# A change to a kernel

A Trainium2 kernel in Tile. Each change is traced through the code before it is run; then its result is given, and at the end why.

## The inputs

From the reference program:

~~~python
D_MODEL = 1024
BATCH = 1
SEQ = 512
DEPTH = 2
N_META = 16
BLOCK = 128
WINDOW = 128
ATT_HEADS = 8
ATT_KV_HEADS = 2
HEAD_DIM = 64
SSM_HEADS = 16
SSM_HEAD_DIM = 64
SSM_INNER = SSM_HEADS * SSM_HEAD_DIM
SSM_GROUPS = 2
SSM_STATE = 64
SSM_CONV = 4
CONF_DIM = D_MODEL
CONF_KERNEL = 31
D_FF = 4 * D_MODEL
EPS = 1e-6
LN_EPS = 1e-5
Q_W = ATT_HEADS * HEAD_DIM
KV_W = ATT_KV_HEADS * HEAD_DIM
BC_W = SSM_GROUPS * SSM_STATE
XBC_W = SSM_INNER + 2 * BC_W
S_Q = Q_W
S_K = S_Q + KV_W
S_V = S_K + KV_W
S_Z = S_V + SSM_INNER
S_XBC = S_Z + XBC_W
IN_W = S_XBC + SSM_HEADS
MIX_W = Q_W + SSM_INNER
N_EVEN = (DEPTH + 1) // 2
N_ODD = DEPTH // 2
FRONT_PAD = BLOCK - N_META
kernel_name = "hybrid_swa_ssd_conformer_trunk"
~~~

The reference program's inputs, by name, type and shape:

~~~text
x: float32 [1, 512, 1024]
meta_tokens: float32 [16, 1024]
mix_norm_even: float32 [1, 1024]
w_in: float32 [1, 1024, 3088]
ssm_conv_w: float32 [1, 4, 1280]
ssm_conv_b: float32 [1, 1280]
dt_bias: float32 [1, 16]
a_log: float32 [1, 16]
d_skip: float32 [1, 16]
ssm_norm_w: float32 [1, 1024]
q_norm: float32 [1, 64]
k_norm: float32 [1, 64]
sinks: float32 [1, 8]
w_out: float32 [1, 1536, 1024]
mix_norm_odd: float32 [1, 1024]
pw1_w: float32 [1, 1024, 2048]
pw1_b: float32 [1, 2048]
dw_w: float32 [1, 31, 1024]
dw_b: float32 [1, 1024]
ln_g: float32 [1, 1024]
ln_b: float32 [1, 1024]
pw2_w: float32 [1, 1024, 1024]
pw2_b: float32 [1, 1024]
mlp_norm: float32 [2, 1024]
w_up: float32 [2, 1024, 4096]
w_down: float32 [2, 4096, 1024]
~~~

## The kernel

This version passes the check below. Parts that the changes do not touch are left out, as marked.

~~~python
from collections import deque
from contextlib import ExitStack
import numpy as np
import concourse.bass as bass
import concourse.tile as tile
from concourse import mybir
from concourse._compat import with_exitstack
F32 = mybir.dt.float32
F32R = mybir.dt.float32r
BF16 = mybir.dt.bfloat16
AF = mybir.ActivationFunctionType
ALU = mybir.AluOpType
AX = mybir.AxisListType
D = 1024
KT = 8
NM = 16
SEQ = 512
T = SEQ + NM
DFF = 4096
HD = 64
TAPS = 31
NEG = -1e30
STREAM = ((0, 272), (272, 256))
BLOCKS = ((0, 1, 2), (3, 4))
def blk(c):
    return (0, NM) if c == 0 else (NM + 128 * (c - 1), 128)
_V = {}
# ... lines 28 to 33 left out
NV = _n
W_B, W_C, W_K, W_VV, W_Q, W_X, W_Z = 0, 1, 2, 3, 4, 8, 16
TABLE = {AF.Sqrt: 1, AF.Exp: 2, AF.Silu: 3, AF.Ln: 4, AF.Sigmoid: 5}
SEM = 70.0
LATE = 600.0
class Op:
    __slots__ = ("ways", "out", "inp", "lat", "late", "table", "dep")
    def __init__(self, ways, out, inp, lat=0.0, late=0.0, table=0):
        self.ways, self.out, self.inp, self.lat, self.late, self.table, self.dep = ways, out, inp, lat, late, table, 0.0
class Sched:
    def __init__(self):
# ... lines 45 to 51 left out
        self.done = set()
# ... lines 53 to 55 left out
        self.log = []
    def part(self, ap):
        t = ap.tensor
        m = self.mem.get(t.name)
        if m is None:
            n = 1
            for x in t.shape[1:]:
                n *= x
            m = self.mem[t.name] = (np.zeros((2, 4, n)), [0.0])
        pat = ap.ap
        n = m[0].shape[2]
        ps = pat[0][0] or n
        p0, f0 = divmod(ap.offset, ps)
        q0, q1 = p0 // 32, (p0 + pat[0][1] + 31) // 32
        a = m[0][:, q0:q1, f0:]
        st = a.strides
        return np.lib.stride_tricks.as_strided(a, a.shape[:2] + tuple(x[1] for x in pat[1:]),
                                               st[:2] + tuple(8 * x[0] for x in pat[1:])), m[1]
    def depend(self, op):
        d = 0.0
        pe = op.ways[0][0] == "P"
        for ap in op.inp:
            d = max(d, self.part(ap)[0][0].max() + SEM)
        for ap in op.out:
            v, last = self.part(ap)
            d = max(d, last[0], v[1].max() + SEM)
            if not (pe or (op.ways[0][0] == "V" and ap.space == bass.MemoryType.PSUM)):
                d = max(d, v[0].max() + SEM)
        op.dep = d
    def start(self, op, way):
        e, ns, _, port = way[:4]
        t = max(op.dep, self.free[e])
        if port and e in "VG":
            t = max(t, self.port["G" if e == "V" else "V"])
        if e == "A" and op.table and op.table != self.table:
            ns += 1283
        return t, t + ns
# ... lines 93 to 115 left out
    def take(self, pool, shape, dtype, tag, bufs, name):
        slots = self.slots.setdefault((id(pool), tag), [])
        if len(slots) < bufs:
            slots.append([None, 0.0, f"{tag}_{len(slots)}", 0])
            slot = slots[-1]
        else:
            free = [x for x in slots if x[0] is None]
            if not free:
                return None
            slot = min(free, key=lambda x: x[1])
        t = pool.tile(list(shape), dtype, tag=slot[2], bufs=1, name=name)
        slot[0], slot[3] = t.tensor.name, 0
        n = 1
        for x in shape[1:]:
            n *= x
        self.mem[slot[0]] = (np.zeros((2, 4, n)), [slot[1]])
        self.home[slot[0]] = slot
        return t
    def drop(self, *tiles):
        for t in tiles:
            name = t.tensor.name
            slot = self.home.pop(name)
            slot[:2] = None, float(self.mem.pop(name)[0].max()) + SEM
    def spawn(self, gen, prio, name):
        self.threads.append([gen, prio, None, None, 0, name])
    def step(self):
# ... lines 142 to 186 left out
    def run(self, until):
        while not until():
            self.step()
@with_exitstack
def trunk(ctx: ExitStack, tc: tile.TileContext, h0, vecs, cmat, atab, atab0, w_in, w_dt, w_out,
          w_up, w_dn, w_p1, w_p2, out):
    nc = tc.nc
    S = Sched()
    spawn, drop = S.spawn, S.drop
    uid = [0]
    def nm(p):
        uid[0] += 1
        return f"{p}{uid[0]}"
    def cols(ap):
        n = 1
        for x in ap.shape[1:]:
            n *= x
        return n
    sb = lambda ap: ap.space != bass.MemoryType.PSUM
    aps = lambda *xs: [x for x in xs if isinstance(x, bass.AP)]
    def TT(o, a, b, op, pool=False):
        n = cols(o)
        ways = [("V", 1.04 * n + 145, lambda: nc.vector.tensor_tensor(o, a, b, op=op), sb(a) and sb(b))]
        if pool:
            ways.append(("G", 2.17 * n + 170, lambda: nc.gpsimd.tensor_tensor(o, a, b, op=op), True))
        return Op(ways, [o], [a, b])
    def STT(o, a, s, b, op0, op1):
        return Op([("V", 1.04 * cols(o) + (145 if isinstance(s, float) else 206),
                    lambda: nc.vector.scalar_tensor_tensor(o, a, s, b, op0=op0, op1=op1), sb(a) and sb(b))],
                  [o], aps(a, s, b))
    def TS(o, a, s1, s2, op0, op1=None):
        kw = {} if op1 is None else {"op1": op1}
        fast = sb(o) and sb(a)
        return Op([("V", 0.52 * cols(o) + 210 if fast else 1.04 * cols(o) + 165,
                    lambda: nc.vector.tensor_scalar(o, a, s1, s2, op0=op0, **kw), fast)], [o], aps(a, s1, s2))
    def VEC(ns, fn, o, *inp, port=False):
        return Op([("V", ns, fn, port)], o if isinstance(o, list) else [o], list(inp))
    def ACT(o, a, f, scale=None, bias=None, accum=None):
        kw = {k: v for k, v in (("scale", scale), ("bias", bias), ("accum_out", accum)) if v is not None}
        ns = 0.836 * cols(o) + 192 + (95 if aps(scale, bias) else 0) + (200 if accum is not None else 0)
        return Op([("A", ns, lambda: nc.scalar.activation(o, a, f, **kw), False)], aps(o, accum), aps(a, scale, bias),
                  table=TABLE.get(f, 0))
    def CP(o, a):
        return Op([("A", 0.836 * cols(o) + 192, lambda: nc.scalar.copy(o, a), False)], [o], [a])
    def VCP(o, a):
        return Op([("V", 1.04 * cols(o) + 150, lambda: nc.vector.tensor_copy(o, a), sb(o) and sb(a))], [o], [a])
    def GCP(o, a):
        return Op([("G", 1.1 * cols(o) + 170, lambda: nc.gpsimd.tensor_copy(o, a), True)], [o], [a])
    def DMA(o, a, kb):
        return Op([("S", kb * 5.2, lambda: nc.sync.dma_start(o, a), False)], aps(o) if sb(o) and o.tensor.name in S.mem else [],
                  [a] if a.tensor.name in S.mem else [])
    def load(o, a, kb):
        S.part(o)
        return DMA(o, a, kb)
    def MM(ms, late=0.0):
        ns = 0.0
        for o, l, r, *_ in ms:
            n = cols(r)
            if r.dtype == F32R:
                ns += max(60.0, 0.4397 * n + 5.6)
            else:
                ns += max(214.0, 1.76 * n + 12) * (0.55 if l.shape[0] <= 64 or cols(l) <= 64 else 1.0)
        def go():
            for o, l, r, st, sp in ms:
                nc.tensor.matmul(o, lhsT=l, rhs=r, start=st, stop=sp)
        return Op([("P", ns, go, False)], [m[0] for m in ms], [x for m in ms for x in m[1:3]], lat=190.0, late=late)
    def TR(ts, late=LATE):
        def go():
            for o, a, i in ts:
                nc.tensor.transpose(o, a, i)
        return Op([("P", 100.0 * len(ts), go, False)], [t[0] for t in ts], [t[1] for t in ts], lat=190.0, late=late)
    def BM(*ms):
        return MM(ms, LATE)
    def take(pool, shape, dtype, tag, bufs, name=None):
        name = nm(name or tag)
        return lambda: S.take(pool, shape, dtype, tag, bufs, name)
    const = ctx.enter_context(tc.tile_pool(name="const", bufs=1))
    keep = ctx.enter_context(tc.tile_pool(name="keep", bufs=1))
    tmp = ctx.enter_context(tc.tile_pool(name="tmp", bufs=1))
    ps = ctx.enter_context(tc.tile_pool(name="ps", bufs=1, space=bass.MemoryType.PSUM))
    BANKS = {"mm": 3, "bg": 3, "at": 2}
    def bank(tag, name):
        return take(ps, [128, 512], F32, tag, BANKS[tag], name)
    wide = [0]
    def pmm(name):
        def f():
            t = bank("mm", name)()
            if t is None and sum(x[3] for x in S.slots.get((id(ps), "bg"), ()) if x[0]) < wide[0]:
                t = bank("bg", name)()
                if t is not None:
                    S.home[t.tensor.name][3] = 1
            return t
        return f
    wm = ctx.enter_context(tc.tile_pool(name="wm", bufs=1, side="right"))
    mx = ExitStack()
    mp = mx.enter_context(tc.tile_pool(name="mp", bufs=1, side="right"))
    mtx = ExitStack()
    mt = mtx.enter_context(tc.tile_pool(name="mt", bufs=1, side="right"))
    m1x = ExitStack()
    m1 = m1x.enter_context(tc.tile_pool(name="m1", bufs=1))
    SIZE = {"wm": 4, "wp": 8}
    POOLS = {"wm": (wm, 4, 4, 4)}
    vec = const.tile([128, NV], F32, name="vec")
    cm = const.tile([128, 650], F32, name="cm")
    ident, mle, mgt, ones = cm[:, 0:128], cm[:, 128:256], cm[:, 256:384], cm[:, 384:512]
    heads, pair, mean = cm[:, 512:520], cm[:, 520:522], cm[:, 522:650]
    def V(name, i=0, n=1):
        return vec[:, _V[name] + i:_V[name] + i + n]
    plan = []
# ... lines 296 to 301 left out
    turn = deque(["wm"])
    def expect(srcs, tot, lead=0, cut=0):
        def pieces(src, k, end):
            while k < end:
                pool = turn[0]
                turn.rotate(-1)
                m = min(SIZE[pool], tot - k)
                plan.append((pool, src[:, k:k + m], m))
                k += m
            return k
        ks = [pieces(src, 0, cut) for src in srcs[:lead]]
        for src, k in zip(srcs, ks):
            pieces(src, k, tot)
        for src in srcs[lead:]:
            pieces(src, 0, tot)
# ... lines 317 to 331 left out
    def th_cast():
        i = 0
        while True:
            yield lambda: i in raws or (over and i >= len(plan))
            if i not in raws:
                return
            pool, _, n = plan[i]
            p, nraw, nsplit, w = POOLS[pool]
            hi = yield take(p, [128, w, 128], F32R, "hi", nsplit, "wh")
            yield CP(hi[:, :n], raws[i][:, :n])
            his[i] = hi
            i += 1
# ... lines 344 to 361 left out
    at_piece = [0]
    def piece():
        i = at_piece[0]
        at_piece[0] += 1
        yield lambda: i in ready
        hi, lo = ready.pop(i)
        return hi, lo, plan[i][2]
    def done_with(hi, lo):
        drop(hi, lo)
        used[0] += 1
    def products(p, pc, k0, ks, tot, x, w0=0, when=None):
        hi, lo, _ = pc
        xh, xl, c0, w = x
        for k in ks:
            if when is not None:
                yield lambda: when(k)
            yield MM([(p[:, :w], hi[:, k - k0], xh[:, k - w0, c0:c0 + w], k == 0, False),
                      (p[:, :w], hi[:, k - k0], xl[:, k - w0, c0:c0 + w], False, False)])
        for k in ks:
            yield MM([(p[:, :w], lo[:, k - k0], xh[:, k - w0, c0:c0 + w], False, k == tot - 1)])
    def dense(name, nts, tot, xs, evac, lead=0, cut=0, when=None):
        nts = list(nts)
        held = []
        for part in range(2 if lead else 0):
            for i, n in enumerate(nts[:lead]):
                if part == 0:
                    bs = []
                    for _ in xs:
                        bs.append((yield pmm(name)))
                    held.append((n, bs, []))
                n, bs, pcs = held[i]
                k = sum(pc[1][2] for pc in pcs)
                new = []
                while k < (cut if part == 0 else tot):
                    new.append((k, (yield from piece())))
                    k += new[-1][1][2]
                pcs += new
                for s, x in enumerate(xs):
                    for k0, pc in pcs:
                        a, b = (k0, min(k0 + pc[2], cut)) if part == 0 else (max(k0, cut), k0 + pc[2])
                        if a < b:
                            yield from products(bs[s], pc, k0, range(a, b), tot, x, 0, when and when[s])
                if part:
                    for _, pc in pcs:
                        done_with(*pc[:2])
                    for s in range(len(xs)):
                        spawn(evac(n, s, bs[s]), 1, name + "ev")
        for n in nts[lead:]:
            pcs = []
            for s, x in enumerate(xs):
                p = yield pmm(name)
                k, i = 0, 0
                while k < tot:
                    if s == 0:
                        pcs.append((yield from piece()))
                    pc = pcs[i]
                    yield from products(p, pc, k, range(k, k + pc[2]), tot, x, 0, when and when[s])
                    if s == len(xs) - 1:
                        done_with(*pc[:2])
                    k += pc[2]
                    i += 1
                spawn(evac(n, s, p), 1, name + "ev")
    def small(shape, tag, bufs=1):
        return tmp.tile(shape, F32, tag=tag, bufs=bufs, name=nm(tag))
    def rsqrt(r, t, v):
        yield ACT(t, v, AF.Sqrt)
        yield VEC(6.2 * cols(r) + 150, lambda: nc.vector.reciprocal(r, t), r, t)
        yield TT(t, r, r, ALU.mult)
        yield TT(t, t, v, ALU.mult)
        yield TS(t, t, -0.5, 1.5, ALU.mult, ALU.add)
        yield TT(r, r, t, ALU.mult)
    rb = [keep.tile([128, 272], F32, name=f"rb{s}") for s in range(2)]
    acc = [keep.tile([128, 272], F32, name=f"acc{s}") for s in range(2)]
    def row_norm(s, a, blocks, eps, key, stay=False):
        nb = len(blocks)
        b0 = blk(blocks[0])[0]
# ... lines 438 to 454 left out
    done = S.done
    def par(gens, prio, name):
        left = [0]
        def run(g):
            yield from g
            left[0] -= 1
        for g in gens:
            left[0] += 1
            spawn(run(g), prio, name)
        yield lambda: left[0] == 0
    def after(*names):
        return lambda: all(n in done for n in names)
    def sumsq(a, x, first, begun, pool=False, at=None):
        n = x.shape[-1]
        if first:
            yield ACT(a[:, :n], x, AF.Square)
            begun.append(1)
        else:
            q = at if at is not None else (yield take(tmp, [128, 272], F32, "sqh", 3))
            yield ACT(q[:, :n], x, AF.Square)
            yield lambda: begun
            yield TT(a[:, :n], a[:, :n], q[:, :n], ALU.add, pool)
            if at is None:
                drop(q)
    def K(tag, dtype, name):
        return take(keep, [128, 8, 272], dtype, tag, 1, name)
    hin = [K(f"kl{s}", F32, f"hin{s}")() for s in range(2)]
    xc = [K(f"kh{s}", F32, f"xc{s}")() for s in range(2)]
    sz = [None, None]
    xh = [mp.tile([128, 8, 272], F32R, name=f"xh{s}") for s in range(2)]
    xl = [mp.tile([128, 8, 272], F32R, name=f"xl{s}") for s in range(2)]
# ... lines 486 to 488 left out
        def one_(k):
            g = V("g_mix", k)
            hk = hin[s][:, k, :n]
            yield after(f"hin{s}{k}")
            yield ACT(xh[s][:, k, :n], hk, AF.Copy, scale=g)
            yield STT(xl[s][:, k, :n], hk, g, xh[s][:, k, :n].bitcast(F32), ALU.mult, ALU.subtract)
            entered[s].add(k)
        yield from par([one_(k) for k in range(8)], 2 * s, "enter")
# ... lines 497 to 499 left out
    rtok = mp.tile([128, 5], F32, name="rtok")
    def th_norm(s):
        n = STREAM[s][1]
        begun = []
        def one_(k):
            yield after(f"hin{s}{k}")
            yield from sumsq(acc[s], hin[s][:, k, :n], k == 0, begun)
        yield from par([one_(k) for k in range(8)], 1 + 2 * s, "norm")
        done.add(f"sq{s}")
        r = yield from row_norm(s, acc[s], BLOCKS[s], 1e-6, f"in{s}")
        done.add(f"rb{s}")
        yield VCP(rtok[:, BLOCKS[s][0]:BLOCKS[s][-1] + 1], r)
        done.add(f"rtok{s}")
    expa = const.tile([128, 16], F32, name="expa")
    dthl = m1.tile([128, 8, 32], F32R, name="dthl")
    mk = lambda name, w=16, dt=F32: mp.tile([128, 5, w], dt, name=name)
    dt, adt, ea, ew, dec = mk("dt"), mk("adt"), mk("ea"), mk("ew"), mk("dec", 8)
    adth, adtl = mk("adth", 16, F32R), mk("adtl", 16, F32R)
    mgtr = mp.tile([128, 128], F32R, name="mgtr")
    def scr(name):
        return take(m1, [128, T + 3], F32, "scr", 3, name)
    def scq(name, i, dtype=F32):
        return take(m1, [128, T], dtype, f"scq{i}", 1, name)
    def th_dt():
# ... lines 524 to 540 left out
        sml = lambda t, w=16: m1.tile([128, 5, w], F32, name=t)
# ... lines 542 to 554 left out
        yield ACT(e, e, AF.Exp, scale=-1.0)
# ... lines 556 to 577 left out
    bc = mp.tile([128, 2, T], F32, name="bc")
    kf = mp.tile([128, T], F32, name="kf")
    qf = mp.tile([128, 4, T], F32, name="qf")
    oh = mp.tile([128, 4, T], F32R, name="oh")
    ol = mp.tile([128, 4, T], F32R, name="ol")
    vtok = mp.tile([128, 5, 128], F32, name="vtok")
    def ev_in(n, ps_):
        yield after("rb0", "rb1")
        def scaled(d):
            for s in range(2):
                c0, w = STREAM[s]
                yield TT(d[:, c0:c0 + w], ps_[s][:, :w], rb[s][:, :w], ALU.mult)
                drop(ps_[s])
# ... lines 591 to 624 left out
    ORDER = [0, 1, *range(W_X, W_X + 4), *range(2, 8), *range(W_X + 4, W_X + 8), *range(16, 24)]
# ... lines 626 to 640 left out
    vspread = mt.tile([128, 4, 128], F32, name="vspread")
# ... lines 642 to 660 left out
    qns = mp.tile([128, 1], F32, name="qns")
    nsink = mp.tile([128, 8], F32, name="nsink")
    at = mp.tile([128, 8, 288], BF16, name="at")
    at0 = mp.tile([16, 8, 16], F32, name="at0")
# ... lines 665 to 683 left out
            def spread_back(i):
                q = yield bank("at", "qk_b")
                for c in BLOCKS[s]:
                    t0, w = blk(c)
                    yield BM(*((q[64 * j:64 * j + 64, t0 - c0:t0 - c0 + w], r[0:w, c, 2 * i + j:2 * i + j + 1].to_broadcast([w, 64]),
                                ident[0:w, 0:w], True, True) for j in range(2)))
                d = (kf if i == 0 else qf[:, i - 1])[:, c0:c0 + n]
                yield STT(d, d, V("kn") if i == 0 else qns, q[:, :n], ALU.mult, ALU.mult)
                drop(q)
# ... lines 693 to 696 left out
    def o_out(p, g, c):
        t0, w = blk(c)
        q0 = 64 * g
        pv = p[q0:q0 + 64, 0:4 * w].rearrange("p (i q) -> p i q", i=4)
        yield CP(oh[q0:q0 + 64, :, t0:t0 + w], pv)
        yield TT(ol[q0:q0 + 64, :, t0:t0 + w], pv, oh[q0:q0 + 64, :, t0:t0 + w].bitcast(F32), ALU.subtract)
    def att0():
# ... lines 704 to 708 left out
        s = mt.tile([16, 8, 16], F32, name="a0s")
        m = mt.tile([16, 8], F32, name="a0m")
        e = mt.tile([16, 8], F32, name="a0e")
        d = mt.tile([16, 8], F32, name="a0d")
# ... lines 713 to 727 left out
        pt = mt.tile([16, 128], F32, name="a0p")
# ... lines 729 to 737 left out
    def att(c):
        t0, w = blk(c)
        nk = 144 if c == 1 else 272
        m0, n0, parts = (128, 0, (c,)) if c == 1 else (0, 16, (c - 1, c))
# ... lines 742 to 744 left out
        else:
            kc = mt.tile([128, 272], F32, tag="kc", bufs=1, name=nm("kc"))
# ... lines 747 to 755 left out
        m, e, d = ([mt.tile([128, 4], F32, tag=f"{tg}{g}", bufs=2, name=nm(tg)) for g in range(2)] for tg in ("am", "ae", "ad"))
        tab = lambda hh: at[:, hh, 144:288] if c == 1 else at[:, hh, 0:272]
        def ttr(p, g, i):
            return VEC(1.04 * nk + 230, lambda: nc.vector.tensor_tensor_reduce(
                Sx[g][:, i, :nk], p[:, :nk], tab(4 * g + i), 1.0, -1e30, op0=ALU.add, op1=ALU.max,
                accum_out=m[g][:, i:i + 1]), [Sx[g][:, i, :nk], m[g][:, i:i + 1]], p[:, :nk], tab(4 * g + i))
# ... lines 762 to 770 left out
        pm = mt.tile([128, 8, 16], F32, tag="pm", bufs=1, name=nm("pm"))
        def softmax(g):
# ... lines 773 to 779 left out
            yield VEC(150, lambda: nc.vector.reciprocal(d[g], d[g]), d[g], d[g])
            def scale(i):
                x = Sx[g][:, i, n0:n1]
                o = TS(x, x, d[g][:, i:i + 1], None, ALU.mult)
                o.ways += ACT(x, x, AF.Copy, scale=d[g][:, i:i + 1]).ways
                yield o
            def scale_m():
                yield TT(pm[:, 4 * g:4 * g + 4], Sx[g][:, :, m0:m0 + 16], d[g].unsqueeze(2).to_broadcast([128, 4, 16]), ALU.mult)
# ... lines 788 to 791 left out
        pmt = mt.tile([128, 128], F32, tag="pmt", bufs=1, name=nm("pmt"))
# ... lines 793 to 795 left out
        for j, vb in enumerate(parts):
            pts = [None, None]
            def turned(g):
                p = yield bank("at", "att_b")
                k0 = n0 + 128 * j
                yield TR([(p[:, i * 128:i * 128 + 128], Sx[g][:, i, k0:k0 + 128], ident) for i in range(4)])
                pts[g] = yield take(mt, [128, 512], F32, f"pt{g}", 1, "pt")
                yield CP(pts[g], p)
                drop(p)
# ... lines 805 to 816 left out
    def th_att():
        yield after("tables")
        spawn(att0(), 3, "att")
        for c in range(1, 5):
            if c == 3:
                yield after("qk1", "att2", "ssd2")
            spawn(att(c), 2, "att")
            yield after(f"soft{c}")
    state = mp.tile([128, 512], F32, name="state")
    def ssd(c):
        s = 0 if c < 3 else 1
        t0, w = blk(c)
        y0 = t0 - STREAM[s][0]
# ... lines 830 to 849 left out
        def inputs(g):
            yield after(f"x{g}")
            xdt[g] = yield take(mt, [128, 8, 64], F32, f"xdt{g}", 1, "xdt")
            q = yield bank("bg", "ssd_c")
            yield TR([(q[:w, k * 128:k * 128 + 128], xc[s][:, 4 * g + k, y0:y0 + w], ident) for k in range(4)])
            yield TT(xdt[g][:w], q[:w].rearrange("p (h d) -> p h d", h=8), bcast(dt, g), ALU.mult)
            drop(q)
            if c < 4:
                xw[g] = yield take(mt, [128, 8, 64], F32, f"xw{g}", 1, "xw")
                yield TT(xw[g][:w], xdt[g][:w], bcast(ew, g), ALU.mult, True)
# ... lines 860 to 885 left out
        def outcome(g):
            wt = [None, None]
            def decays(q4):
                h4 = 8 * g + 4 * q4
                wt[q4] = yield take(mt, [128, 4, 128], F32, "wt", 2, "wt")
                R = []
                for j, ad in enumerate((adth, adtl)):
                    R.append((yield take(mt, [128, 4, 128], F32R, f"R{j}", 1, "R")))
                    o = TT(R[j][:w, :, :w], mle[:w, :w].unsqueeze(1).to_broadcast([w, 4, w]),
                           ad.bitcast(F32)[:w, c, h4:h4 + 4].unsqueeze(2).to_broadcast([w, 4, w]), ALU.mult, True)
                    o.ways[1] = (o.ways[1][0], 1.7 * 4 * w + 170, *o.ways[1][2:])
                    yield o
                q = yield bank("bg", "ssd_d")
                pv = q[:w].rearrange("p (h l) -> p h l", h=4)[:, :, :w]
                yield BM(*((pv, mgtr[:w, :w], R[j][:w, :, :w], j == 0, j == 1) for j in range(2)))
                drop(*R)
                yield ACT(pv, pv, AF.Exp)
                yield TT(wt[q4][:w, :, :w], pv, cbm[:w, g, :w].unsqueeze(1).to_broadcast([w, 4, w]), ALU.mult)
                drop(q)
            yield from par([decays(0), decays(1)], 2, "ssd")
            q = yield bank("bg", "ssd_e")
            if c:
                yf = y[g].rearrange("p h d -> p (h d)")
                yield BM(*((q[:, k * 128:k * 128 + w], yf[:w, k * 128:k * 128 + 128], ident[:w, :w], k == 0, False)
                           for k in range(4)))
                drop(y[g])
            for k in range(4):
                yield BM(*((q[64 * j:64 * j + 64, k * 128:k * 128 + w], xdt[g][:w, 2 * k + j],
                            wt[k // 2][:w, 2 * k % 4 + j, :w], c == 0 and k == 0, k == 3) for j in range(2)))
            drop(*wt, xdt[g])
            for k in range(4):
                x = xc[s][:, 4 * g + k, y0:y0 + w]
                yield STT(x, x, V("dskip", 4 * g + k), q[:, k * 128:k * 128 + w], ALU.mult, ALU.add)
            drop(q)
        yield from par([outcome(0), outcome(1)], 2, "ssd")
        drop(cbm)
        done.add(f"ssd{c}")
    normed = [set(), set()]
    sh, sl = xh, xl
    def ssd_norm(s):
        c0, n = STREAM[s]
        y = xc[s]
        nb = len(BLOCKS[s])
        a = []
        for g in range(2):
            a.append((yield take(tmp, [128, 272], F32, "sqa", 2)))
        begun = [[], []]
        def gated(k):
            yk = y[:, k, :n]
            yield after(f"z{s}{k // 4}")
            yield TT(yk, yk, sz[s][:, k, :n], ALU.mult, True)
            yield from sumsq(a[k // 4], yk, k % 4 == 0, begun[k // 4], True)
        yield from par([gated(k) for k in range(8)], 1, "ssd_norm")
        p = yield bank("bg", "sn_a")
        yield BM(*((p[:, g * nb + i:g * nb + i + 1], a[g][:, blk(c)[0] - c0:blk(c)[0] - c0 + 128], ones[:, 0:1], True, True)
                   for g in range(2) for i, c in enumerate(BLOCKS[s])))
        v = small([128, 16], "rs_vsn")[:, :2 * nb]
        yield TS(v, p[:, :2 * nb], 1.0 / 512, 1e-6, ALU.mult, ALU.add)
        drop(p, *a)
        r, t = (small([128, 16], x)[:, :2 * nb] for x in ("rs_rsn", "rs_tsn"))
        yield from rsqrt(r, t, v)
        for g in range(2):
            p = yield bank("bg", "sn_b")
            yield BM(*((p[:, blk(c)[0] - c0:blk(c)[0] - c0 + blk(c)[1]],
                        r[0:blk(c)[1], g * nb + i:g * nb + i + 1].to_broadcast([blk(c)[1], 128]),
                        ident[0:blk(c)[1], 0:blk(c)[1]], True, True) for i, c in enumerate(BLOCKS[s])))
            yield after("in")
            def split_(k):
                yk = y[:, k, :n]
                yield STT(yk, yk, V("ssmn", k), p[:, :n], ALU.mult, ALU.mult)
                yield CP(sh[s][:, k, :n], yk)
                yield TT(sl[s][:, k, :n], yk, sh[s][:, k, :n].bitcast(F32), ALU.subtract, True)
                normed[s].add(k)
            yield from par([split_(k) for k in range(4 * g, 4 * g + 4)], 1, "ssd_norm")
            drop(p)
        done.add(f"norm{s}")
    def th_ssd():
        for c in range(5):
            if c == 3:
                yield after("norm0")
            spawn(ssd(c), 2, "ssd")
            yield after(f"state{c}")
    def th_ssd_norm():
        for s in range(2):
            yield after(*(f"ssd{c}" for c in BLOCKS[s]))
            yield from ssd_norm(s)
    def tables():
        yield lambda: len(conv4) > 1
        for hh in range(8):
            raw = yield scr("atr")
            yield load(raw[:, :288], atab[:, hh], 144)
            yield CP(at[:, hh], raw[:, :288])
            drop(raw)
        yield load(at0, atab0, 8)
        done.add("tables")
    def load_h(s, k, n):
        c0, w = STREAM[s]
        yield load(hin[s][:, k:k + n, :w], h0[:, k:k + n, c0:c0 + w], 0.5 * n * w)
        for j in range(k, k + n):
            done.add(f"hin{s}{j}")
    def load_const():
        yield load(vec[:, 8:], vecs[:, 8:], 220)
        yield load(cm, cmat, 325)
        spawn(th_const(), 2, "const")
    def th_const():
        yield ACT(expa, V("alog", 0, 16), AF.Exp)
        yield TS(qns, V("qn"), HD ** -0.5, None, ALU.mult)
        yield TS(nsink, V("sink", 0, 8), -1.0, None, ALU.mult)
        done.add("const")
    def th_dtw():
        raw = yield scr("dtw")
        d = raw[:, :128].rearrange("p (k h) -> p k h", k=8)
        yield load(d, w_dt, 64)
        yield CP(dthl[:, :, 0:16], d)
        yield TT(dthl[:, :, 16:32], d, dthl[:, :, 0:16].bitcast(F32), ALU.subtract)
        drop(raw)
        done.add("dtw")
    def run_th(g, name):
        spawn(g, 2, name)
        yield lambda: True
    def pause(name):
        yield lambda: not any(th[5] == name for th in S.threads)
    def prep(cnt, s, xh_, xl_, g, key, blocks, eps=1e-6):
        def f(k, c0, n, p, other):
            xo = c0 - STREAM[s][0] if key != "fn" else 0
            hk = h[0][:, k, c0:c0 + n]
            gk = V(g, k)
            x, y = xh_[:, k, xo:xo + n], xl_[:, k, xo:xo + n]
            hp = p[:, :n]
            yield other(hp)
            yield ACT(x, hp, AF.Copy, scale=gk)
            yield STT(y, hp, gk, x.bitcast(F32), ALU.mult, ALU.subtract)
            cnt.add(k)
            yield CP(hk, hp)
            yield from sumsq(acc[s][:, xo:xo + n], hp, k == 0, begun, False, p[:, 256:512] if n == 256 else None)
            drop(p)
            cnt.add(("sq", k))
            if len(cnt) == 16:
                spawn(stats(), 0, "stats")
        begun = []
        def stats():
            c0 = blk(blocks[0])[0] - (STREAM[s][0] if key != "fn" else blk(blocks[0])[0])
            yield from row_norm(s, acc[s][:, c0:], blocks, eps, f"{key}{s}")
            done.add(f"{key}{s}")
        return f
    h = [None]
    lt = [None]
    KHr = [None, None]
    KLr = [None, None]
    def next_inputs(s):
        drop(xc[s], sz[s])
        KHr[s] = yield K(f"kh{s}", F32R, f"nh{s}")
        KLr[s] = yield K(f"kl{s}", F32R, f"nl{s}")
    cnts = {}
    def has(key):
        return lambda k: k in cnts.setdefault(key, set())
    def out_proj(s, pr, nlead):
        post = [None]
        c0, w = STREAM[s]
        def ev(n, p):
            hk = yield take(lt[0], [128, 272], F32, "ut", 2)
            yield load(hk[:, :w], h0[:, n, c0:c0 + w], 0.5 * w)
            yield lambda: n in go
            yield from post[0](n, c0, w, p, lambda u: TT(u, u, hk[:, :w], ALU.add))
            drop(hk)
        go = set()
        X = ((oh, ol, c0, w), (sh[s], sl[s], 0, w))
        def part(p, pc, k):
            for a, b, x, w0, when in ((k, min(4, k + pc[2]), X[0], 0, None),
                                      (max(4, k), k + pc[2], X[1], 4, lambda k: k - 4 in normed[s])):
                if a < b:
                    yield from products(p, pc, k, range(a, b), 12, x, w0, when)
            done_with(*pc[:2])
        lead = []
        for n in range(nlead):
            p = yield pmm(f"out{s}")
            lead.append(p)
            spawn(ev(n, p), 1, f"out{s}ev")
            pc = yield from piece()
            yield from part(p, pc, 0)
        yield after(f"norm{s}")
        yield from next_inputs(s)
        post[0] = pr(s)
        for n in range(8):
            if n < nlead:
                p, k = lead[n], 4
            else:
                p, k = (yield pmm(f"out{s}")), 0
                spawn(ev(n, p), 1, f"out{s}ev")
            while k < 12:
                pc = yield from piece()
                yield from part(p, pc, k)
                k += pc[2]
            go.add(n)
    def mlp(layer, q, streams, lead=0, cut=4, dlead=0, dcut=6):
        name = f"up{layer}{q}" + "".join("AB"[t[0]] for t in streams)
        up = [set() for _ in streams]
        def ev_up(n, i, p):
            s, _, _, xo, w, _, key, ah, al, _ = streams[i]
            j = n - 8 * q
            yield after(key)
            u = p[:, :w]
            yield STT(u, u, 0.0, rb[s][:, :w], ALU.max, ALU.mult)
            yield ACT(u, u, AF.Square)
            yield CP(ah[:, j, :w], u)
            yield TT(al[:, j, :w], u, ah[:, j, :w].bitcast(F32), ALU.subtract)
            drop(p)
            up[i].add(j)
        def ev_dn(n, i, p):
            s, _, _, _, w, c0, _, _, _, post = streams[i]
            yield from post(n, c0, w, p)
        yield from dense(name, range(8 * q, 8 * q + 8), 8, [t[1:5] for t in streams], ev_up, lead, cut,
                         [has(t[6]) for t in streams])
        yield from dense(name.replace("up", "dn"), range(8), 8, [(t[7], t[8], 0, t[4]) for t in streams], ev_dn,
                         dlead, dcut, [(lambda k, u=u: k in u) for u in up])
    def add_h(n, c0, w, p):
        hn = h[0][:, n, c0:c0 + w]
        yield TT(hn, p[:, :w], hn, ALU.add)
        drop(p)
    def add_and(post):
        def f(n, c0, w, p):
            yield from post(n, c0, w, p, lambda u: TT(u, u, h[0][:, n, c0:c0 + w], ALU.add))
        return f
    def plan_mlp(layer, q, lead=0, cut=4, dlead=0, dcut=6):
        expect([w_up[layer, n] for n in range(8 * q, 8 * q + 8)], 8, lead, cut)
        expect([w_dn[layer, n, :, 8 * q:8 * q + 8] for n in range(8)], 8, dlead, dcut)
    NQ = 4
    def main():
        expect([w_in[n] for n in ORDER], 8)
        expect([w_out[n] for n in range(8)], 12, 3, 4)
        plan_mlp(0, 0, 2, 4, 2, 4)
        plan_mlp(0, 1, 0, 0, 2, 4)
        extra.update({0: [load_h(0, 0, 1)], 1: [load_h(0, 1, 1), load_h(0, 2, 2)], 2: [load_h(0, 4, 2), load_h(0, 6, 2)],
                      4: [load_h(1, 0, 2), load_h(1, 2, 2), load_h(1, 4, 2), load_h(1, 6, 2), load_const()],
                      5: [run_th(th_dtw(), "dtw")], 8: [run_th(tables(), "tables")]})
        for s in range(2):
            spawn(th_enter(s), 2 * s, f"enter{s}")
            spawn(th_norm(s), 1 + 2 * s, f"norm{s}")
        spawn(th_dt(), 2, "dt")
        spawn(th_silu(), 2, "silu")
        spawn(th_qk_norm(), 2, "qk")
        spawn(th_ssd(), 2, "ssd")
        spawn(th_ssd_norm(), 1, "ssd_norm")
        X = [(xh[s], xl[s], 0, STREAM[s][1]) for s in range(2)]
        lead = []
        for n in range(2):
            p = yield bank("mm", "in")
# ... lines 1133 to 1144 left out
        for n in ORDER[2:]:
            b, pcs = [], []
            for s in range(2):
                p = yield bank("mm", "in")
                b.append(p)
                for i, k in enumerate((0, 4)):
                    if s == 0:
                        pcs.append((yield from piece()))
                    yield from products(p, pcs[i], k, range(k, k + 4), 8, X[s])
                    if s:
                        done_with(*pcs[i][:2])
            spawn(ev_in(n, b), 1, "inev")
        done.add("in")
        yield after("att0", "att2", "qk1")
        for x in ("inev", "qk", "silu", "dt"):
            yield from pause(x)
        m1x.close()
        hp = ctx.enter_context(tc.tile_pool(name="hp", bufs=1))
        h[0] = hp.tile([128, 8, T], F32, name="h")
        lt[0] = ctx.enter_context(tc.tile_pool(name="lt", bufs=1))
        cn = [cnts.setdefault(f"nx{s}", set()) for s in range(2)]
        pr = lambda s: prep(cn[s], s, KHr[s], KLr[s], "g_mlp0", "nx", BLOCKS[s])
        yield from out_proj(0, pr, 3)
        A = [(0, KHr[0], KLr[0], 0, STREAM[0][1], STREAM[0][0], "nx0"), None]
        a0 = (xh[0], xl[0])
        yield from mlp(0, 0, [(*A[0], *a0, add_h)], 2, 4, 2, 4)
        yield from mlp(0, 1, [(*A[0], *a0, add_h)], 0, 0, 2, 4)
        yield after("norm1", "att4")
        for x in ("ssd", "att", "ssd_norm"):
            yield from pause(x)
        mtx.close()
        wp = ctx.enter_context(tc.tile_pool(name="wp", bufs=1))
        POOLS["wp"] = (wp, 3, 3, 8)
        turn.clear()
        turn.extend(["wp"] * 3 + ["wm"] * 2)
        expect([w_out[n] for n in range(8)], 12)
        plan_mlp(0, 2, 0, 0, 2)
        plan_mlp(0, 3, 0, 0, 2)
        expect([w_p1[n] for n in range(16)], 8, 4, 6)
        for q in range(NQ):
            plan_mlp(0, q, 0, 0, 2)
        expect([w_p1[n] for n in range(16)], 8, 4, 6)
        expect([w_p2[n] for n in range(8)], 8)
        for q in range(NQ):
            plan_mlp(1, q, 4 if q == 0 else 0, 6, 2)
        expect([w_p2[n] for n in range(8)], 8)
        for q in range(4):
            plan_mlp(1, q, 4 if q == 0 else 0, 6, 2)
        over.append(True)
        wide[0] = 1
        yield from out_proj(1, pr, 0)
        A[1] = (1, KHr[1], KLr[1], 0, STREAM[1][1], STREAM[1][0], "nx1")
        yield from pause("dn01Aev")
        yield from pause("out1ev")
        mx.close()
        lp = ctx.enter_context(tc.tile_pool(name="lp", bufs=1))
        AH = [[lp.tile([128, 8, 272], F32R, name=f"a{'hl'[j]}{s}") for j in range(2)] for s in range(2)]
        U = lp.tile([128, 8, TAPS - 1 + T], F32, name="U")
        Y = lp.tile([128, 8, T], F32, name="Y")
        yield Op([("G", 400, lambda: nc.gpsimd.memset(U[:, :, 0:TAPS - 1], 0.0), True)], [U[:, :, 0:TAPS - 1]], [])
        cc = [cnts.setdefault(f"cn{s}", set()) for s in range(2)]
        prc = [add_and(prep(cc[s], s, KHr[s], KLr[s], "g_odd", "cn", BLOCKS[s])) for s in range(2)]
        hasU = [set(), set()]
        def th_conv(s):
            c0 = NM if s == 0 else STREAM[s][0]
            n = 256
            for k4 in (0, 4):
# ... lines 1212 to 1226 left out
                done.add(f"conv{s}{k4}")
        def pw1(s, lead):
            c0, n = STREAM[s]
            sgs = {}
            def ev(i, _, p):
                yield after(f"cn{s}")
                t = p[:, :n]
                yield TT(t, t, rb[s][:, :n], ALU.mult)
                k = i // 2
                if i % 2 == 0:
                    sg = yield take(lp, [128, 272], F32, "sg", 2)
                    yield ACT(sg[:, :n], t, AF.Sigmoid, bias=V("pb1", 8 + k))
                    drop(p)
                    sgs[k] = sg
                else:
                    yield lambda: k in sgs
                    yield STT(U[:, k, TAPS - 1 + c0:TAPS - 1 + c0 + n], t, V("pb1", k), sgs[k][:, :n],
                              ALU.add, ALU.mult)
                    drop(p, sgs[k])
                    hasU[s].add(k)
            yield from dense(f"pw1{s}", range(16), 8, [(KHr[s], KLr[s], 0, n)], ev, lead, 6, [has(f"cn{s}")])
        def th_ln(s, dh, dl, guard):
# ... lines 1249 to 1256 left out
            halves = []
            def places(p, *at):
                halves[:] = [p[:, i:i + n] for i in at]
            def place():
                return lambda: [halves.pop()] if halves else None
# ... lines 1262 to 1266 left out
            def centred(k):
                yield TT(yk(k), yk(k), p[:, :n], ALU.subtract)
                if k:
                    u, = yield place()
                    yield from sumsq(a, yk(k), False, begun, False, u)
                    halves.append(u)
                else:
                    yield from sumsq(a, yk(k), True, begun)
# ... lines 1275 to 1282 left out
            def split_(k):
                u, = yield place()
                yield STT(yk(k), yk(k), V("lng", k), r[:, :n], ALU.mult, ALU.mult)
                yield ACT(u, yk(k), AF.Silu, bias=V("lnb", k))
                yield CP(dh[:, k, :n], u)
                yield TT(dl[:, k, :n], u, dh[:, k, :n].bitcast(F32), ALU.subtract)
                halves.append(u)
                cnts.setdefault(f"ln{s}", set()).add(k)
            yield from par([split_(k) for k in range(8)], 1, "ln_")
            drop(r, q)
        def pw2(s, dh, dl, post):
            c0 = NM if s == 0 else STREAM[s][0]
            def ev(n, _, p):
                yield from post(n, c0, 256, p, lambda u: STT(u, u, V("pb2", n), h[0][:, n, c0:c0 + 256], ALU.add, ALU.add))
            yield from dense(f"pw2{s}", range(8), 8, [(dh, dl, 0, 256)], ev, 0, 0, [has(f"ln{s}")])
            done.add(f"pw2{s}")
# ... lines 1299 to 1313 left out
        F = [(s, KHr[1 - s], KLr[1 - s], 0, 256, (NM, STREAM[1][0])[s], f"fn{s}") for s in range(2)]
        def fin(n, c0, w, p):
            o = yield take(lt[0], [128, 272], F32, "ut", 2)
            yield TT(o[:, :w], p[:, :w], h[0][:, n, c0:c0 + w], ALU.add)
            drop(p)
            yield DMA(out[n * 128:n * 128 + 128, c0 - NM:c0 - NM + w], o[:, :w], 128)
            drop(o)
# ... lines 1321 to 1335 left out
def _tiles(w):
    K, N = w.shape
    return w.reshape(K // 128, 128, N // 128, 128).transpose(2, 1, 0, 3)
# ... lines 1339 to 1361 left out
def kernel(**inputs):
# ... lines 1363 to 1368 left out
    h0 = np.concatenate([a["meta_tokens"], a["x"][0]], axis=0)
    h0 = h0.T.reshape(8, 128, T).transpose(1, 0, 2)
    col = lambda v: v.reshape(-1, 128).T
    rep = lambda v: np.broadcast_to(v[None], (128, v.shape[0]))
    parts = {
# ... lines 1374 to 1377 left out
        "qn": np.tile(a["q_norm"][0], 2)[:, None], "kn": np.tile(a["k_norm"][0], 2)[:, None],
# ... lines 1379 to 1390 left out
    w_out = _tiles(np.concatenate([wo[:512][heads], wo[512:]], axis=0))
# ... lines 1392 to 1398 left out
    for name, v in (("h0", h0), ("vecs", vecs), ("cmat", cm), ("atab", tab), ("atab0", tab0), ("w_in", w_in),
# ... lines 1400 to 1402 left out
        args.append(nc.dram_tensor(f"in_{name}", v.shape, mybir.dt.from_np(v.dtype), kind="ExternalInput").ap())
    o = nc.dram_tensor("out_t", (D, SEQ), F32, kind="ExternalOutput").ap()
# ... lines 1405 to 1409 left out
~~~

## The check

Each version is built for the chip and then run in the instruction-level simulator with its race detector on. The run must end, and the outputs must be finite and agree with the reference within bounds. A version can fail by a data race, a semaphore race, a deadlock, NaN or inf, wrong values, a read of memory that it has not written, or a refusal by the build. The simulator fills memory that was never written with NaN and refuses most reads of bytes that still belong to an earlier tile. Tile gives a tile its slot at its first write; tiles of one tag take their slots in the order in which the code first writes them, while other ready work may be reordered; a deadlock over slots is found when the kernel is built.

## Change 1, to the kernel above

~~~diff
--- before.py
+++ after.py
@@ -903,24 +903,36 @@
                 yield TT(wt[q4][:w, :, :w], pv, cbm[:w, g, :w].unsqueeze(1).to_broadcast([w, 4, w]), ALU.mult)
                 drop(q)
             yield from par([decays(0), decays(1)], 2, "ssd")
+            yield lambda: turned[g]
             q = yield bank("bg", "ssd_e")
-            if c:
-                yf = y[g].rearrange("p h d -> p (h d)")
-                yield BM(*((q[:, k * 128:k * 128 + w], yf[:w, k * 128:k * 128 + 128], ident[:w, :w], k == 0, False)
-                           for k in range(4)))
-                drop(y[g])
             for k in range(4):
                 yield BM(*((q[64 * j:64 * j + 64, k * 128:k * 128 + w], xdt[g][:w, 2 * k + j],
-                            wt[k // 2][:w, 2 * k % 4 + j, :w], c == 0 and k == 0, k == 3) for j in range(2)))
+                            wt[k // 2][:w, 2 * k % 4 + j, :w], True, True) for j in range(2)))
             drop(*wt, xdt[g])
+            if c:
+                x = xc[s][:, 4 * g:4 * g + 4, y0:y0 + w]
+                yield TT(x, x, q.rearrange("p (k l) -> p k l", k=4), ALU.add)
+            else:
+                for k in range(4):
+                    x = xc[s][:, 4 * g + k, y0:y0 + w]
+                    yield STT(x, x, V("dskip", 4 * g + k), q[:, k * 128:k * 128 + w], ALU.mult, ALU.add)
+            drop(q)
+        turned = [not c, not c]
+        def turn(g):
+            q = yield bank("bg", "ssd_h")
+            yf = y[g].rearrange("p h d -> p (h d)")
+            yield TR([(q[:, k * 128:k * 128 + w], yf[:w, k * 128:k * 128 + 128], ident[:w, :w]) for k in range(4)])
+            drop(y[g])
             for k in range(4):
                 x = xc[s][:, 4 * g + k, y0:y0 + w]
                 yield STT(x, x, V("dskip", 4 * g + k), q[:, k * 128:k * 128 + w], ALU.mult, ALU.add)
             drop(q)
-        yield from par([outcome(0), outcome(1)], 2, "ssd")
+            turned[g] = True
+        yield from par([turn(g) for g in range(2) if c] + [outcome(0), outcome(1)], 2, "ssd")
         drop(cbm)
         done.add(f"ssd{c}")
     normed = [set(), set()]
+    rg = [None, None]
     sh, sl = xh, xl
     def ssd_norm(s):
         c0, n = STREAM[s]
@@ -934,7 +946,15 @@
             yk = y[:, k, :n]
             yield after(f"z{s}{k // 4}")
             yield TT(yk, yk, sz[s][:, k, :n], ALU.mult, True)
+            if s == 0:
+                spawn(parts(k), 1, "ssd_norm")
             yield from sumsq(a[k // 4], yk, k % 4 == 0, begun[k // 4], True)
+        def parts(k):
+            yk, gk = y[:, k, :n], V("ssmn", k)
+            yield after("in")
+            yield ACT(sh[s][:, k, :n], yk, AF.Copy, scale=gk)
+            yield STT(sl[s][:, k, :n], yk, gk, sh[s][:, k, :n].bitcast(F32), ALU.mult, ALU.subtract)
+            normed[s].add(k)
         yield from par([gated(k) for k in range(8)], 1, "ssd_norm")
         p = yield bank("bg", "sn_a")
         yield BM(*((p[:, g * nb + i:g * nb + i + 1], a[g][:, blk(c)[0] - c0:blk(c)[0] - c0 + 128], ones[:, 0:1], True, True)
@@ -949,6 +969,11 @@
             yield BM(*((p[:, blk(c)[0] - c0:blk(c)[0] - c0 + blk(c)[1]],
                         r[0:blk(c)[1], g * nb + i:g * nb + i + 1].to_broadcast([blk(c)[1], 128]),
                         ident[0:blk(c)[1], 0:blk(c)[1]], True, True) for i, c in enumerate(BLOCKS[s])))
+            if s == 0:
+                rg[g] = yield take(tmp, [128, 272], F32, "sqa", 2, "rg")
+                yield CP(rg[g][:, :n], p[:, :n])
+                drop(p)
+                continue
             yield after("in")
             def split_(k):
                 yk = y[:, k, :n]
@@ -958,6 +983,7 @@
                 normed[s].add(k)
             yield from par([split_(k) for k in range(4 * g, 4 * g + 4)], 1, "ssd_norm")
             drop(p)
+        yield lambda: len(normed[s]) == 8
         done.add(f"norm{s}")
     def th_ssd():
         for c in range(5):
@@ -1039,60 +1065,84 @@
     cnts = {}
     def has(key):
         return lambda k: k in cnts.setdefault(key, set())
-    def out_proj(s, pr, nlead):
+    def out_first(s, pr):
+        c0, w = STREAM[s]
+        X = ((oh, ol, c0, w), (sh[s], sl[s], 0, w), (sh[s], sl[s], 0, w))
         post = [None]
+        def ev(g, n, p):
+            hn = h[0][:, n, c0:c0 + w]
+            if g == 0:
+                hk = yield take(lt[0], [128, 272], F32, "ut", 2)
+                yield load(hk[:, :w], h0[:, n, c0:c0 + w], 0.5 * w)
+                yield TT(hn, p[:, :w], hk[:, :w], ALU.add)
+                drop(p, hk)
+                return
+            yield lambda: rg[g - 1] is not None
+            yield TT(p[:, :w], p[:, :w], rg[g - 1][:, :w], ALU.mult)
+            if g == 1:
+                yield from add_h(n, c0, w, p)
+            else:
+                yield from add_and(post[0])(n, c0, w, p)
+        for g in range(3):
+            if g == 2:
+                yield after(f"norm{s}")
+                yield from next_inputs(s)
+                post[0] = pr(s)
+            for n in range(8):
+                p = yield pmm(f"out{s}")
+                pc = yield from piece()
+                yield from products(p, pc, 0, range(4), 4, X[g], -4 * max(g - 1, 0),
+                                    (lambda k, g=g: 4 * (g - 1) + k in normed[s]) if g else None)
+                done_with(*pc[:2])
+                spawn(ev(g, n, p), 1, f"out{s}ev")
+        yield from pause(f"out{s}ev")
+    def out_proj(s, pr):
         c0, w = STREAM[s]
         def ev(n, p):
             hk = yield take(lt[0], [128, 272], F32, "ut", 2)
             yield load(hk[:, :w], h0[:, n, c0:c0 + w], 0.5 * w)
-            yield lambda: n in go
-            yield from post[0](n, c0, w, p, lambda u: TT(u, u, hk[:, :w], ALU.add))
+            yield from post(n, c0, w, p, lambda u: TT(u, u, hk[:, :w], ALU.add))
             drop(hk)
-        go = set()
         X = ((oh, ol, c0, w), (sh[s], sl[s], 0, w))
-        def part(p, pc, k):
-            for a, b, x, w0, when in ((k, min(4, k + pc[2]), X[0], 0, None),
-                                      (max(4, k), k + pc[2], X[1], 4, lambda k: k - 4 in normed[s])):
-                if a < b:
-                    yield from products(p, pc, k, range(a, b), 12, x, w0, when)
-            done_with(*pc[:2])
-        lead = []
-        for n in range(nlead):
-            p = yield pmm(f"out{s}")
-            lead.append(p)
-            spawn(ev(n, p), 1, f"out{s}ev")
-            pc = yield from piece()
-            yield from part(p, pc, 0)
         yield after(f"norm{s}")
         yield from next_inputs(s)
-        post[0] = pr(s)
+        post = pr(s)
         for n in range(8):
-            if n < nlead:
-                p, k = lead[n], 4
-            else:
-                p, k = (yield pmm(f"out{s}")), 0
-                spawn(ev(n, p), 1, f"out{s}ev")
+            p, k = (yield pmm(f"out{s}")), 0
             while k < 12:
                 pc = yield from piece()
-                yield from part(p, pc, k)
+                for a, b, x, w0 in ((k, min(4, k + pc[2]), X[0], 0), (max(4, k), k + pc[2], X[1], 4)):
+                    if a < b:
+                        yield from products(p, pc, k, range(a, b), 12, x, w0)
+                done_with(*pc[:2])
                 k += pc[2]
-            go.add(n)
+            spawn(ev(n, p), 1, f"out{s}ev")
     def mlp(layer, q, streams, lead=0, cut=4, dlead=0, dcut=6):
         name = f"up{layer}{q}" + "".join("AB"[t[0]] for t in streams)
         up = [set() for _ in streams]
         def ev_up(n, i, p):
             s, _, _, xo, w, _, key, ah, al, _ = streams[i]
             j = n - 8 * q
-            yield after(key)
             u = p[:, :w]
-            yield STT(u, u, 0.0, rb[s][:, :w], ALU.max, ALU.mult)
+            if q:
+                yield after(key)
+                yield STT(u, u, 0.0, rb[s][:, :w], ALU.max, ALU.mult)
+            else:
+                yield TS(u, u, 0.0, None, ALU.max)
             yield ACT(u, u, AF.Square)
             yield CP(ah[:, j, :w], u)
             yield TT(al[:, j, :w], u, ah[:, j, :w].bitcast(F32), ALU.subtract)
             drop(p)
             up[i].add(j)
         def ev_dn(n, i, p):
-            s, _, _, _, w, c0, _, _, _, post = streams[i]
+            s, _, _, _, w, c0, key, _, _, post = streams[i]
+            if q == 0:
+                r2 = acc[s][:, :w]
+                yield after(key)
+                if (key, 2) not in done:
+                    done.add((key, 2))
+                    yield TT(r2, rb[s][:, :w], rb[s][:, :w], ALU.mult)
+                yield TT(p[:, :w], p[:, :w], r2, ALU.mult)
             yield from post(n, c0, w, p)
         yield from dense(name, range(8 * q, 8 * q + 8), 8, [t[1:5] for t in streams], ev_up, lead, cut,
                          [has(t[6]) for t in streams])
@@ -1109,10 +1159,18 @@
     def plan_mlp(layer, q, lead=0, cut=4, dlead=0, dcut=6):
         expect([w_up[layer, n] for n in range(8 * q, 8 * q + 8)], 8, lead, cut)
         expect([w_dn[layer, n, :, 8 * q:8 * q + 8] for n in range(8)], 8, dlead, dcut)
+    def warm():
+        z = at.rearrange("p h k -> p (h k)")[:, 0:512]
+        yield VEC(300, lambda: nc.vector.memset(z, 0.0), z)
+        p = yield bank("at", "warm")
+        for _ in range(11):
+            yield Op([("P", 430, lambda: nc.tensor.matmul(p, lhsT=z[:, 0:128], rhs=z, start=True, stop=True), False)], [p], [z])
+        drop(p)
     NQ = 4
     def main():
+        yield from warm()
         expect([w_in[n] for n in ORDER], 8)
-        expect([w_out[n] for n in range(8)], 12, 3, 4)
+        plan.extend(("wm", w_out[n, :, k:k + 4], 4) for k in (0, 4, 8) for n in range(8))
         plan_mlp(0, 0, 2, 4, 2, 4)
         plan_mlp(0, 1, 0, 0, 2, 4)
         extra.update({0: [load_h(0, 0, 1)], 1: [load_h(0, 1, 1), load_h(0, 2, 2)], 2: [load_h(0, 4, 2), load_h(0, 6, 2)],
@@ -1164,7 +1222,8 @@
         lt[0] = ctx.enter_context(tc.tile_pool(name="lt", bufs=1))
         cn = [cnts.setdefault(f"nx{s}", set()) for s in range(2)]
         pr = lambda s: prep(cn[s], s, KHr[s], KLr[s], "g_mlp0", "nx", BLOCKS[s])
-        yield from out_proj(0, pr, 3)
+        yield from out_first(0, pr)
+        drop(*rg)
         A = [(0, KHr[0], KLr[0], 0, STREAM[0][1], STREAM[0][0], "nx0"), None]
         a0 = (xh[0], xl[0])
         yield from mlp(0, 0, [(*A[0], *a0, add_h)], 2, 4, 2, 4)
@@ -1192,7 +1251,7 @@
             plan_mlp(1, q, 4 if q == 0 else 0, 6, 2)
         over.append(True)
         wide[0] = 1
-        yield from out_proj(1, pr, 0)
+        yield from out_proj(1, pr)
         A[1] = (1, KHr[1], KLr[1], 0, STREAM[1][1], STREAM[1][0], "nx1")
         yield from pause("dn01Aev")
         yield from pause("out1ev")
~~~

### Trace

1. The hunks in order:
   - `ssd.outcome`: the `y` transpose leaves bank `ssd_e`. A new `turn(g)` uses `bg` bank `ssd_h`, with flags `turned`.
   - `ssd_norm`: `parts(k)` writes `sh[0]`, `sl[0]` unnormalised. `rg[g]` takes tag `sqa` (2 slots).
   - `out_first`: three groups of 8 outputs with 4 k-tiles each, `mm` banks, `ut` tiles and `h`.
   - `out_proj`: no lead, and `ev` is spawned after the products.
   - `mlp`, q == 0: `rb` is applied squared after the down product, and the square is kept in `acc[s]`.
   - `warm`: memset of part of `at`, then 11 matmuls into an `at` bank.
   - `main`: `plan.extend`, `out_first`, `drop(*rg)`, `out_proj(1, pr)`.

2. PSUM flags in `outcome`. Each of the 8 matmuls now has `True, True` and writes rows 64j to 64j+63, columns 128k to 128k+w-1. The Trainium skill's PSUM page says a first-matmul flag clears written-bits over bank × quadrant but leaves the data. No later matmul adds to those columns, so every block survives. For c = 0, w is 16 and the reads are `q[:, k*128:k*128+w]`, exactly the written columns. For c ≥ 1, w is 128, all 512 columns are written, and `q.rearrange` [128,4,128] matches `x` [128,4,128].

3. Arithmetic for c ≥ 1. `turn` emits x = x·dskip + yᵀ, then outcome emits x = x + q. Is the order held? `turned[g] = True` runs after the fourth STT has been yielded, and outcome passes `yield lambda: turned[g]` before its bank. For c = 0, `turned = [not c, not c]` is True and no `turn` is started. Each transpose is [128,128] fp32 with `ident`, the form `inputs` already uses. The creation of `y` is in left-out lines of `ssd`. The old `outcome` read it without a wait of its own.

4. Can `turn` starve? It takes a `bg` bank and then waits only on its own ops. Outcome holds its two `wt` tiles while waiting for `turned`, but `turn` needs no `wt`. A blocked `decays` of the other group stops at its `wt` take, before any bank. No cycle forms. The local `def turn` hides the deque only inside `ssd`, where the printed lines never use the deque.

5. `parts(k)`. It is spawned after the gating TT on `yk`, and stream 0 no longer rewrites `yk` after that. `sh[0]` is `xh[0]`, the moving operand of the w_in products. `yield after("in")` keeps the overwrite behind them in emission order, and Tile adds the semaphores. `normed` fills only after both writes are yielded. `norm0` needs all eight plus both `rg`, so `drop(xc[s], sz[s])` in `next_inputs` comes after every reader.

6. `sqa` slots. `a[0]`, `a[1]` are dropped after `sn_a`, then `rg[0]`, `rg[1]` take the two slots. `ssd_norm(1)` needs both, so does it block the drop? `out_first(0)` waits for `norm0`, its pieces and its own ev threads, none of which depends on `norm1`. `drop(*rg)` follows `pause("out0ev")`, so all readers are emitted. `norm1` is awaited only after two `mlp` calls. No deadlock.

7. `rg` readiness. `rg[g] = yield take(...)` makes the entry non-None before `yield CP(rg[g][:, :n], p[:, :n])` is emitted. `ev` tests only `rg[g - 1] is not None`. Can an ev emit its multiply in between?
   - For g = 2, products start after `norm0`, which is added after the loop with both CPs. Closed.
   - For g = 1, nothing but the flag orders them. A waiting ev could go ahead, since the multiply's inputs look old to `depend`.
   - Time: group 0 is 8·4·3 = 96 matmuls at 0.4397·272+5.6 ≈ 125 ns, about 12 µs. The first of group 1 adds 1.5 µs, about 13.5 µs after `out_first` begins, and that begins after `pause("inev")`.
   - The norm chain after the last z evacuation is about 0.76 µs gate, 0.4 square, 0.8 add, 1.5 for six small matmuls, 1.5 for Sqrt with its table load, 1.5 for the vector steps, and 1 for the three `sn_b` matmuls: 8 to 9 µs, plus contention.

   So `rg[0]` should be written some microseconds earlier, provided `ssd2` finished during the long z part of ORDER. `step` is partly left out, so this stays possible rather than shown.

8. `out_first` indices. The plan is k = 0, 4, 8 outer and n inner. Consumption is g outer, n inner, one piece of 4 each, so they match. First trip: g=0, n=0 uses `oh[:, 0..3, 0:272]`. Middle: g=1 has w0 = 0, so `sh[:, 0..3]`, gate k. Last: g=2 has w0 = -4, so `sh[:, 4..7]`, gate 4+k. Start is at k == 0, stop at k == 3. Groups 1 and 2 are multiplied by `rg[0]`, `rg[1]`, a per-token factor that commutes with the contraction. `g_mix`-like gains `ssmn` are inside `parts`.

9. Order on `h[:, n]`. ev(0,n) writes it, ev(1,n) adds, ev(2,n) adds and finishes. Could ev(1,n) pass ev(0,n)? Each ev holds one of 3 `mm` banks until its last use, and `wide[0]` is 0, so `bg` is not borrowed. Seven outputs lie between the two for one n. ev(0,n) would have to stay stalled while these seven pass through the other two banks. Its only needs are a `ut` tile and a load, so that does not arise. `post[0]` is set before any g = 2 ev is spawned.

10. `rg` content. Blocks 0, 1, 2 cover columns 0–15, 16–143, 144–271 of `sn_b`, so the CP of 272 columns reads written bytes.

11. relu(u)²·r² equals (relu(u)·r)², and r² is per token, so it may follow the down product. The ten-field tuple yields `key` in place seven. `acc[s]` was read by `row_norm` before `key` was done. Its next printed writer is the `prep` of a later norm, in the down evacuations of the last q. `row_norm` is partly left out.

12. Flag before op again: `done.add((key, 2))` precedes `yield TT(r2, ...)`. A second `ev_dn` could then multiply by the old `acc`. The first `ev_dn` of a stream comes after 8 up outputs of 24 matmuls, about 24 µs, so `key` should be long done and the r2 op ready at once. The second ev of that stream is spawned at least 12 matmuls, 1.5 µs, later. With two streams, the keys and `acc` differ. The r2 op goes first on an ordinary schedule.

13. `out_proj(1)`. The per-k gate is gone, but `yield after(f"norm{s}")` covers all eight. Pieces split at 4 by `a < b`, and pieces of 8 or 4 both give ranges inside 0..11. ev is spawned after the products, so `go` is not needed. `hk` is dropped after its one add.

14. `warm`. `z` is 512 bf16 columns, memset first. Matmul [128,128]ᵀ × [128,512] fills exactly one 2 KiB bank in fp32. `tables` overwrites `at` later, ordered by Tile. The plan is filled a little later. The loader, partly left out, already had to wait for plan growth later in `main`. No SBUF tag grows.

15. Weighing: no certain fault was met. The riskiest access is the group 1 read of `rg[0]` (step 7), closed only by the 12 µs of group 0 matmuls ahead of it. The r2 read of step 12 is similar but with a clearer margin. If either fired, it would be an unwritten read or wrong values. The forecast is a pass.

Verdict before the run: it passes the check (chance of passing: 77 in 100).

### Result

The version read memory that it had not written, or went out of bounds.

~~~text
RuntimeError: Attempt to read data for sbuf tensor rg625_3097 (id: 420) accessed memory that's potentially conflicting with
  - sqa526_2938 (line 126, id: 391)
~~~

## Trying a fix

Step 7 found this: `rg625_3097` (id 420) is read before its `CP`, while its bytes still belong to `sqa526_2938` (id 391, line 126). The repair publishes `rg[g]` only after the copy. Step 12's early `(key, 2)` flag is the same slip and is mended too.

~~~diff
--- before.py
+++ after.py
@@ -971,6 +971,7 @@
                         ident[0:blk(c)[1], 0:blk(c)[1]], True, True) for i, c in enumerate(BLOCKS[s])))
             if s == 0:
-                rg[g] = yield take(tmp, [128, 272], F32, "sqa", 2, "rg")
-                yield CP(rg[g][:, :n], p[:, :n])
+                rt = yield take(tmp, [128, 272], F32, "sqa", 2, "rg")
+                yield CP(rt[:, :n], p[:, :n])
+                rg[g] = rt
                 drop(p)
                 continue
@@ -1140,7 +1141,9 @@
                 r2 = acc[s][:, :w]
                 yield after(key)
-                if (key, 2) not in done:
+                if (key, 1) not in done:
+                    done.add((key, 1))
+                    yield TT(r2, rb[s][:, :w], rb[s][:, :w], ALU.mult)
                     done.add((key, 2))
-                    yield TT(r2, rb[s][:, :w], rb[s][:, :w], ALU.mult)
+                yield after((key, 2))
                 yield TT(p[:, :w], p[:, :w], r2, ALU.mult)
             yield from post(n, c0, w, p)
~~~

Group 1 now multiplies only after the copy into its `rg` tile has been emitted, and the down products only after the square. Waiting evacuations may hold all three `mm` banks, but the norm chain uses `bg` banks and needs none of these, so no cycle forms. No tile or slot is added. What remains is a second fault hidden behind the first, such as a misordered update of `h`; a pass is likely. Chance of passing: 85 in 100.

The patched version passed the check.

The pass confirms that publishing `rg[g]` after its copy cures the fault; the patched version was not run on a chip. It gives up no needed overlap, since the multiply needs the copied values anyway. The patch relies on a thread resuming only after its yielded op has been emitted; that code is in `step`, which is partly left out, and the pass agrees with it. The second edit, for step 12's `(key, 2)`, orders only the emission of a true dependence. No run tested that edit alone, so the pass does not prove that it was needed.

## Why change 1 failed

The deciding rules are the stated one, that the simulator refuses most reads of bytes that still belong to an earlier tile, and the code's own emission order. Before the change there was no `rg`: `par` spawned the `split_` threads after the `sn_b` matmuls had been yielded, and they read `p` directly. A chip would likely be harmed (not run): in the failing order the multiply would use the slot's old contents, and no semaphore would bring the later copy forward.

The trace in hindsight. Step 7 found the exact pair, then discounted it: "So `rg[0]` should be written some microseconds earlier". It made `ssd2` a proviso that nothing shown secures: `main` waits for `att0`, `att2`, `qk1` and the paused threads, none of them `ssd` or `ssd_norm`. Its chain of 8 to 9 µs also charged one gate and one square, while four tiles wait on each z flag and need four squares and four scaled copies on ScalarE: 4 × (419 + 514) ns, about 3.7 µs. The terms it lists add up to about 7.5 µs. The printed test `rg[g - 1] is not None` and the zeroed `self.mem` in `take` showed that a waiting `ev` could pass the copy. Step 15 repeated the time estimate as closure.

Step 12 met the same pattern in `done.add((key, 2))` and again relied on timing. Its "at least 12 matmuls" fits the printed calls with `dcut` 4. The later q == 0 plans leave `dcut` at 6, so only 2 k-tiles, or 6 matmuls per stream, follow the cut; the matching `mlp` calls are left out. There `acc` is an old, written tile, so a slip would give wrong values. The patched version sets that flag after the square has been yielded and makes each `ev_dn` of q == 0 wait for it.

To carry over. When cooperative threads hand over a tile through a shared variable or flag, check that it is set after the writing op has been yielded, or that another wait puts every reader after that op, as `norm0` does for group 2, and treat an estimated time margin as no ordering.
